# A change to a kernel

A Trainium2 kernel in raw Bass. Each change is traced through the code before it is run; then its result is given, and at the end why.

## The inputs

From the reference program:

~~~python
D_MODEL = 1024
BATCH = 1
SEQ = 256
DEPTH = 2
RET_HEADS = 4
RET_QK_DIM = 128
RET_V_DIM = 256
MLSTM_HEADS = 4
MLSTM_QK_DIM = 128
MLSTM_V_DIM = 256
CONV_WIDTH = 4
CHUNK = 128
D_FF = -(-8 * D_MODEL // (3 * 256)) * 256
ROPE_BASE = 10000.0
NORM_EPS = 1e-5
DEEPNORM_ALPHA = (2 * DEPTH) ** 0.25
DEEPNORM_BETA = (8 * DEPTH) ** -0.25
RET_QK = RET_HEADS * RET_QK_DIM
RET_V = RET_HEADS * RET_V_DIM
ML_QK = MLSTM_HEADS * MLSTM_QK_DIM
ML_V = MLSTM_HEADS * MLSTM_V_DIM
IN_SIZES = (RET_QK, RET_QK, RET_V, RET_V, 2 * ML_QK, ML_V, ML_V, MLSTM_HEADS, MLSTM_HEADS, D_MODEL, D_MODEL)
IN_BETA = (1.0, 1.0, DEEPNORM_BETA, 1.0, 1.0, DEEPNORM_BETA, 1.0, 1.0, 1.0, 1.0, 1.0)
IN_OFFSETS = tuple(int(o) for o in np.cumsum(IN_SIZES)[:-1])
D_IN = int(sum(IN_SIZES))
HEAD_DIM = 64
D_MIX = D_MODEL
N_HEADS_TOTAL = D_MIX // HEAD_DIM
N_HEADS_DIL = N_HEADS_TOTAL // 2
N_LRU_BLOCKS = N_HEADS_TOTAL // 4
N_HEADS_SB = N_HEADS_TOTAL // 4
W_DIL = N_HEADS_DIL * HEAD_DIM
def setup_inputs(seed=0):
    out = dict(first_inputs(seed))
    for name, value in second_inputs(seed + 1).items():
        if name != "x":
            out[name + "_2"] = value
    return out
def setup_inputs(seed=0):
    import zlib
    import numpy as np
    out = dict(_drawn_inputs(seed))
    spreads = {}
    factors = {'b_merge': 8.0,
     'conv_b': 8.0,
     'ret_norm_g': 8.0,
     'mlstm_norm_g': 8.0,
     'norm_gain_2': 4.582,
     'conv_b_2': 3.469,
     'gate_a_b_2': 33.561,
     'gate_x_b_2': 22.343}
    for name, (base, spread) in spreads.items():
        noise = np.random.default_rng([zlib.crc32(name.encode()), seed]).standard_normal(out[name].shape)
        drawn = base * np.exp(spread * noise) if base else spread * noise
        out[name] = __import__('jax').numpy.asarray(drawn.astype(out[name].dtype))
    for name, factor in factors.items():
        out[name] = (out[name] * factor).astype(out[name].dtype)
    return out
~~~

## The kernel

This version passes the check below. Parts that the changes do not touch are left out, as marked.

~~~python
from contextlib import ExitStack
import numpy as np
import concourse.bass as bass
from concourse import mybir
F32 = mybir.dt.float32
F32R = mybir.dt.float32r
ALU = mybir.AluOpType
ACT = mybir.ActivationFunctionType
AX = mybir.AxisListType
P = 128
S = 256
D = 1024
DEPTH = 2
H = 4
DV = 256
# ... lines 16 to 23 left out
LINE = 64
# ... lines 25 to 41 left out
def constants():
# ... lines 43 to 51 left out
    dec = np.where(rel[None] >= 0, np.exp(lg[:, None, None] * np.maximum(rel, 0)[None]), 0.0) * 128.0 ** -0.5
# ... lines 53 to 77 left out
def units_of(A):
    out = []
    def cols(w, c0, n, skew=0):
# ... lines 81 to 153 left out
def tables(units):
    at, end, half, n, h, u = {}, {}, {}, 0, 0, 0
    for l in range(DEPTH):
        for name in B1:
            at[name, l], n = n, n + 1
            u += 1 if name == "gate" else 5 if (name, l) == ("mv0", 0) else 6 if name in ("dn0", "dn1") else 2
            end[name, l] = u
            if name in ("out1", "ff0", "ff1", "dn1") or (l == 1 and name in ("mv0", "mv1")):
# ... lines 162 to 185 left out
def program(nc, A, out):
# ... lines 187 to 193 left out
    top = ExitStack()
    with top:
        def sb(name, shape, dt=F32, ctx=top):
            return ctx.enter_context(nc.sbuf_tensor(name, shape, dt))
        def sem(name):
            return top.enter_context(nc.semaphore(name))
        cst = sb("cst", [P, NCST])
        par = sb("par", [P, DEPTH, NPAR])
        pick = sb("pick", [P, 8], F32R)
        sb("gap_par", [P, 40])
        raw = [sb(f"raw{i}", [P, KU * 512]) for i in range(RAW)]
        wh = [sb(f"wh{i}", [P, KU * 512 + LINE], F32R) for i in range(RING)]
        wl = [sb(f"wl{i}", [P, KU * 512 + LINE], F32R) for i in range(RING)]
        X = sb("X", [P, 2, D])
        xh = sb("xh", [P, 8, S], F32R)
        xl = sb("xl", [P, 8, S], F32R)
        rows2 = sb("rows2", [P, D])
        small = sb("small", [P, 256])
        hb = sb("hb", [P, DEPTH, 16])
        ls = sb("ls", [P, 8, 4])
        areas = ExitStack()
        with areas:
            a1 = lambda n, s, d=F32: sb(n, s, d, areas)
            mqk = a1("mqk", [P, 8, S])
            mv = a1("mv", [P, 2, H, 258])
            a1("gap", [P, LINE - 16])
            rqT = a1("rqT", [P, H, S])
            rkT = a1("rkT", [P, H, S])
            rv = a1("rv", [P, 2, D])
            hml = a1("hml", [P, 2, D])
            hret = a1("hret", [P, 2, D])
            ga = a1("ga", [P, 8, S])
# ... lines 226 to 231 stand in the diff
            orh, orl = a2("orh", [P, 8, S]), a2("orl", [P, 8, S])
            mxh, mxl = a2("mxh", [P, 8, S]), a2("mxl", [P, 8, S])
        with ExitStack() as areas:
            a3 = lambda n, s, d=F32R: sb(n, s, d, areas)
            hdh, hdl = a3("hdh", [P, 22, S]), a3("hdl", [P, 22, S])
        with ExitStack() as areas:
            sb("pad1", [P, 14400], F32, areas)
            rows = sb("rows", [P, 2, D], F32, areas)
        with ExitStack() as areas:
            sb("pad3", [P, 14400 + 2 * S], F32, areas)
            msplit = sb("msplit", [P, S], F32R, areas)
        with ExitStack() as areas:
            a4 = lambda n, s, d=F32: sb(n, s, d, areas)
# ... lines 245 to 253 left out
            zz = a4("zz", [P, H, 384])
            tp = [a4(f"tp{i}", [P, 384]) for i in range(5)]
        with ExitStack() as areas:
            sb("pad6", [P, 14848], F32, areas)
            gw = sb("gw", [P, 4, P], F32, areas)
        with ExitStack() as areas:
            sb("pad2", [P, 4096], F32, areas)
            ee = sb("ee", [P, H, 384], F32, areas)
        with ExitStack() as areas:
            sb("pad4", [P, 4096], F32, areas)
            eel = sb("eel", [P, H, 384], F32R, areas)
            below, ones = sb("below", [P, P], F32R, areas), sb("ones", [P, P], F32R, areas)
            sb("pad5", [P, 256], F32, areas)
            eeh = sb("eeh", [P, H, 384], F32R, areas)
        ps = [top.enter_context(nc.psum_tensor(f"ps{i}", [P, 512], F32)) for i in range(8)]
        s_raw = [sem(f"s_raw{i}") for i in range(RAW)]
        s_first = [sem(f"s_first{u}") for u in range(HEAD)]
        s_hi, s_lo, s_used, s_half = sem("s_hi"), sem("s_lo"), sem("s_used"), sem("s_half")
        s_free = [sem(f"s_free{i}") for i in range(4)]
        s_fill = [sem(f"s_fill{i}") for i in range(4)]
        s_drain = [sem(f"s_drain{i}") for i in range(4)]
        s_cst, s_par, s_x, s_warm, s_gw, s_row, s_row2, s_out, s_last = (
            sem(n) for n in ("s_cst", "s_par", "s_x", "s_warm", "s_gw", "s_row", "s_row2", "s_out", "s_last"))
        s_xT = [sem(f"s_xT{q}") for q in range(3)]
        s_xh, s_xl, s_xn, s_rm = sem("s_xh"), sem("s_xl"), sem("s_xn"), sem("s_rm")
# ... lines 279 to 286 stand in the diff
            sem("s_mixed"), sem("s_mixh"), sem("s_mix"), sem("s_gate"), sem("s_ffm"), sem("s_hidh"), sem("s_hid"), sem("s_hbias"))
        s_rope, s_den, s_prob, s_silu, s_yraw, s_yh, s_y = (
            sem("s_rope"), sem("s_den"), sem("s_prob"), sem("s_silu"), sem("s_yraw"), sem("s_yh"), sem("s_y"))
        s_ln, s_tail, s_stick, s_conv2, s_lra, s_lre, s_lrv, s_lrs = (
            sem("s_ln"), sem("s_tail"), sem("s_stick"), sem("s_conv2"), sem("s_lra"), sem("s_lre"), sem("s_lrv"), sem("s_lrs"))
        def C(name, a=0, b=None, rows_=P):
            o, n = CST[name]
            return cst[0:rows_, o + a:o + (n if b is None else b)]
# ... lines 295 to 297 left out
        ident = C("ident")
# ... lines 299 to 301 left out
        tok_half = lambda t: slice(P * t, P * t + P)
        col_half = lambda c: slice(512 * c, 512 * c + 512)
        def main(name, l):
            g = AT[name, l]
            return ps[2 * (g % 2)], ps[2 * (g % 2) + 1]
# ... lines 307 to 333 left out
        negM, tri = C("negm"), C("ptri")
        dall = hret[:, :, :].rearrange("p t c -> p (t c)")
        dd_of = lambda h: dall[:, 384 * h:384 * h + 384]
# ... lines 337 to 350 left out
        early = rv[:, :, :].rearrange("p t c -> p (t c)"), hret[:, :, :].rearrange("p t c -> p (t c)")
# ... lines 352 to 356 left out
        def sync(sp):
            for u in range(NU):
# ... lines 359 to 370 left out
                if u == 7:
                    sp.dma_start(cst[:, :], A["cst"]).then_inc(s_cst, 16)
                if u == 18:
                    sp.dma_start(X[:, :, :], A["x"].rearrange("(t p) c -> p t c", p=P)).then_inc(s_x, 16)
            for t in range(2):
                for c in range(2):
# ... lines 377 to 380 left out
                    sp.dma_start(out[P * t:P * t + P, col_half(c)], xn(t)[:, col_half(c)]).then_inc(s_out, 16)
            sp.wait_ge(s_out, 64)
        def gpsimd(pool):
            def power(o, in_, n, before, v, after):
                pool.wait_ge(before, v)
                pool.tensor_tensor(o, in_, C("mhalf", 0, n), ALU.pow).then_inc(after, 1)
# ... lines 387 to 390 left out
            pool.wait_ge(s_cst, 16)
# ... lines 392 to 417 left out
        def tensor(pe):
# ... lines 419 to 424 left out
            def mm(o, a, b, start):
                return pe.matmul(o, a, b, start=start, stop=False, skip_group_check=True)
# ... lines 427 to 525 left out
            def pair(a, b, l, ready, after, third, fifth):
                unit = [take() for _ in range(3)]
                for t in range(2):
                    bank = open_bank(a, l, t)
                    half_k(t, bank, xh, xl, ready, 0, unit[0], False)
                    half_k(t, bank, xh, xl, ready, KU, unit[1], True)
                    if t == 1:
                        third()
                    half_k(t, open_bank(b, l, t), xh, xl, ready, 0, unit[2], False, after if t == 0 else None)
                last = take()
                for t in range(2):
                    half_k(t, main(b, l)[t], xh, xl, ready, KU, last, True)
                    if t == 0:
                        fifth()
            def turn_x(l, tag, t, v, src, seen, q):
                bank, fill = open_aux(f"{tag}{t}{q}", l)
                pe.wait_ge(seen, v + 2 * t + q + 1)
                for g in range(4):
                    r = pe.transpose(bank[:, tok_half(g)], src[:, P * (4 * q + g):P * (4 * q + g) + P], ident)
                r.then_inc(fill, 1)
            def gate(l):
# ... lines 547 to 549 left out
                for k in range(nk):
                    both = wh[u % RING][:, P * k:P * k + P]
                    mm(bank[:, 0:S], both, xh[:, k, :], k == 0)
                    r = mm(bank[:, 0:S], both, xl[:, k, :], False)
                r.then_inc(s_used, 1)
            def gate_turn(l):
                bank, fill = open_aux("gt", l)
                if l == 0:
                    pe.wait_ge(s_cst, 16)
                main_done("gate", l, 0)
                for t in range(2):
                    r = mm(bank[:, 8 * t:8 * t + 8], g8[:, tok_half(t)], C("fold"), t == 0)
                r.then_inc(fill, 1)
            def gate_sums(l):
                bank, fill = open_aux("gm", l)
                pe.wait_ge(s_logf, l + 1)
                for t in range(2):
                    mm(bank[:, tok_half(t)], irep[:, tok_half(t)], ident, t == 0)
                mm(bank[:, 0:S], frep[:, 0:P], tri, False)
                mm(bank[:, P:S], frep[:, P:S], tri[:, 0:P], False).then_inc(fill, 1)
                bank, fill = open_aux("gb", l)
                mm(bank[:, 0:4], tri[:, 0:P], fcol[:, 0, :], True)
                mm(bank[:, 4:8], tri[:, P:S], fcol[:, 0, :], False)
                mm(bank[:, 4:8], tri[:, 0:P], fcol[:, 1, :], False).then_inc(fill, 1)
            def gate_floor(l):
                bank = aux("gb", l)[0]
                pe.wait_ge(s_gcol, l + 1)
                for t in range(2):
                    r = mm(bank[:, 4 * t:4 * t + 4], msplit[:, tok_half(t)], pick[:, 0:4], False)
# ... lines 579 to 582 left out
            def ml_scores(l, h):
                bank, fill = open_aux(f"s{h}", l)
                pe.wait_ge(s_mqk, l + 1)
                mm(bank[:, 0:S], mqk[:, 4 + h, 0:P], mqk[:, h, :], True)
                mm(bank[:, S:S + P], mqk[:, 4 + h, P:S], mqk[:, h, P:S], False).then_inc(fill, 1)
            def ml_values(l, h, t):
                bank, fill = open_aux(f"v{h}{t}", l)
                if t == 0:
                    aux_done(f"s{h}", l)
                if h == 0 and t == 0:
                    main_done("mv1", l, 0)
# ... lines 594 to 600 stand in the diff
                if h == 0:
                    pe.wait_ge(s_rot, 4 * l + 4)
                mm(bank[:, 0:S], rkT[:, h, 0:P], rqT[:, h, :], True)
                mm(bank[:, S:S + P], rkT[:, h, P:S], rqT[:, h, P:S], False).then_inc(fill, 1)
            def ret_values(l, h):
                bank, fill = open_aux(f"rp{h}", l)
# ... lines 607 to 616 stand in the diff
                if kp == 0:
                    pe.wait_ge(s_gated, seen)
                for k2 in range(2):
                    for t in range(2):
                        k = 2 * kp + k2
                        r = pe.transpose(bank[:, S * k2 + P * t:S * k2 + P * t + P], src[:, t, tok_half(k)], ident)
                r.then_inc(fill, 1)
# ... lines 624 to 641 left out
            def hidden_turn(l, j, t):
                bank, fill = open_aux(f"f{j}{t}", l)
                main_done(f"ff{j}", l, t)
                for k in range(2):
                    r = pe.transpose(bank[:, tok_half(k)], tmp[2 + t][:, tok_half(k)], ident)
# ... lines 647 to 654 left out
            nothing = lambda: None
            pe.wait_ge(s_warm, 1)
            for n in range(5):
                mm(ps[7][:, 0:S], gb[:, 0, 0:P], gb[:, 0, :], n == 0)
            for l in range(DEPTH):
                xw = x_whole(2 * l)
                one = lambda name, lh, ll, ready, mode, nu=2: group(SIDE1, steps, name, l, nu, lh, ll, ready, mode)
                if l == 0:
                    one("mv0", xh, xl, xw, "tok", 5)
                    one("mv1", xh, xl, xw, "tok")
                else:
                    pair("mv0", "mv1", l, x_part(2), lambda q: turn_x(0, "xb", 1, 4, X[:, 1, :], s_xn, q), nothing, nothing)
                gate(l)
                one("mqk0", xh, xl, xw, "col")
                one("mqk1", xh, xl, xw, "col")
                for name in ("rv0", "rv1"):
# ... lines 671 to 681 left out
                pair("ff0", "ff1", l, x_part(2 * l + 1), lambda q: turn_x(l, "xa", 1, 8 * l, X[:, 1, :], s_xn, q),
# ... lines 683 to 698 left out
            def dil_scores(l, pr):
# ... lines 700 to 702 left out
                for hh in range(2):
# ... lines 704 to 706 left out
                    mm(bank[:, P:P + S], q_[:, P:S], k_[:, :], False).then_inc(fill, 1)
# ... lines 708 to 725 left out
            def stick_scores(l, g):
                for h in (2 * g, 2 * g + 1):
# ... lines 728 to 734 left out
                    mm(bank[:, S:S + P], k_[:, P:S], q_[:, P:S], False).then_inc(fill, 1)
# ... lines 736 to 828 left out
            for l in range(DEPTH):
                tag, at = ("xb", 1) if l == 0 else ("2x", 0)
                one = lambda name, mode: group(SIDE2, steps2, name, l, 2, xh, xl, x_whole(4 + l), mode)
                pair("q", "k", l, x_part(4 + l), lambda q: turn_x(at, tag, 1, 4 * l, xn(1), s_rm, q), nothing, nothing)
# ... lines 833 to 837 left out
                project(l, nothing if l == DEPTH - 1 else lambda: [turn_x(0, "2x", 0, 4, xn(0), s_rm, q) for q in range(2)])
            assert use == NU
        def scalar(act):
# ... lines 841 to 846 left out
            def highs(upto):
                nonlocal high
                while high < min(upto, NU):
# ... lines 850 to 854 left out
                    if units[u][1] == 8:
                        hi, _, src = gate_columns_of(u)
                        act.activation(hi, src, ACT.Copy).then_inc(s_hi, 1)
                    else:
                        act.activation(stretch(wh, u, 0, m), source(u)[:, 0:m], ACT.Copy).then_inc(s_hi, 1)
# ... lines 860 to 863 left out
            def own(r):
                nonlocal count
                count += 1
                r.then_inc(s_act, 1)
                act.wait_ge(s_act, count)
            def main_full(name, l, t=1):
                act.wait_ge(*done(name, l, t))
            def freed_by(name, l, t):
                return freed(name, l, t)[0]
# ... lines 873 to 884 left out
            def split_x(tag, l, t, v):
                for q in range(2):
                    bank, fill, drained, n = aux(f"{tag}{t}{q}", l)
                    act.wait_ge(fill, n + 1)
                    act.activation(xh[:, 4 * q:4 * q + 4, tok_half(t)], bank[:, :].rearrange("p (k t) -> p k t", k=4), ACT.Copy).then_inc(s_xh, 1)
            def nle():
                act.preload_act_table_set("natural_log_exp_and_others")
            def exp_set():
# ... lines 893 to 900 stand in the diff
            def floor_of_max(l):
                act.wait_ge(s_gbias, l + 1)
                bank, _, drained, _ = aux("gb", l)
                act.activation(gcol[:, 1, :, :], bank[:, 0:8].rearrange("p (t h) -> p t h", t=2), ACT.Exp).then_inc(drained, 1)
            def decay(l, h):
                _, _, drained, n = aux(f"d{h}", l)
                act.wait_ge(drained, n + 1)
                act.activation(dd_of(h), dd_of(h), ACT.Exp).then_inc(s_dec, 1)
            def conv_bias(l, i, j):
                if j == 0:
                    name, o0 = f"mqk{i}", PAR["convw"][0] + 16 * i
                    main_full(name, l)
                    banks = main(name, l)
# ... lines 914 to 916 left out
                    r.then_inc(s_conv, 1)
            def silu_qk(l):
                act.preload_act_table_set("silu_and_others")
                free, v = freed("mqk1", l, 1)
                act.wait_ge(free, v + 1)
                act.activation(mqk[:, :, :], mqk[:, :, :], ACT.Silu).then_inc(s_mqk, 1)
            def ml_values(l, h, t):
                bank, _, drained, _ = aux(f"v{h}{t}", l)
                k = 2 * h + t
                act.wait_ge(s_vstat, 8 * l + k + 1)
                act.activation(small[:, 160 + k:161 + k], bank[:, 256:257], ACT.Abs)
                act.activation(hml[:, t, DV * h:DV * h + DV], bank[:, 0:256], ACT.Copy).then_inc(drained, 1)
# ... lines 929 to 935 stand in the diff
                    bank = main("r" + which, l)[b]
                    if which == "k":
                        act.wait_ge(s_rot, 4 * l + b + 1)
                    act.activation(tmp[3 + b][0:64, :], bank[64:P, :], ACT.Copy)
                    act.activation(tmp[3 + b][64:P, :], bank[0:64, :], ACT.Copy).then_inc(s_swap, 1)
            def ret_values(l, h):
                bank, _, drained, _ = aux(f"rp{h}", l)
                act.wait_ge(s_rstat, 4 * l + h + 1)
                act.activation(hret[:, :, DV * h:DV * h + DV], bank[:, :].rearrange("p (t d) -> p t d", t=2), ACT.Copy).then_inc(drained, 1)
            def merge_gate(l, dst, name, b0, o0):
                main_full(name, l)
                banks = main(name, l)
                if l == 0:
                    act.wait_ge(s_hbias, 1)
                for j in range(4):
                    r = act.activation(dst[:, b0 + j, :], banks[j // 2][:, S * (j % 2):S * (j % 2) + S], ACT.Tanh,
                                       bias=hb[:, l, o0 + b0 + j:o0 + b0 + j + 1], scale=0.5)
                    if j % 2 == 1:
                        r.then_inc(freed_by(name, l, j // 2), 1)
            def out_gate(l, i):
                name = ("rg0", "rg1", "mo0", "mo1")[i]
                main_full(name, l)
                for t in range(2):
                    if i:
                        act.wait_ge(s_gated, 8 * l + 2 * (i - 1) + t + 1)
                    bank, free = main(name, l)[t], freed_by(name, l, t)
                    if i < 2:
                        act.activation(tmp[t][:, :], bank[:, :], ACT.Silu).then_inc(free, 1)
                    else:
                        act.activation(tmp[t][:, :], bank[:, :], ACT.Tanh, scale=0.5).then_inc(free, 1)
            def spread(l, tag, kp, dst, gain):
                bank, fill, _, n = aux(f"{tag}{kp}", l)
                act.wait_ge(fill, n + 1)
                for k2 in range(2):
                    k = 2 * kp + k2
                    r = act.activation(dst[:, k, :], bank[:, S * k2:S * k2 + S], ACT.Copy, scale=R(gain, l, k, k + 1))
                r.then_inc(s_sph, 1)
            def mix_high(l, c):
                act.wait_ge(s_mixed, 2 * l + c + 1)
                act.activation(mxh[:, 4 * c:4 * c + 4, :], ga[:, 4 * c:4 * c + 4, :], ACT.Copy).then_inc(s_mixh, 1)
            def first_ff(l, j, t):
# ... lines 977 to 980 left out
                act.activation(tmp[t][:, 0:256], main(f"ff{j}", l)[t][:, 0:256], ACT.Silu).then_inc(s_gate, 1)
            def hidden_turn(l, j, t):
                bank, fill, drained, n = aux(f"f{j}{t}", l)
                act.wait_ge(fill, n + 1)
                act.activation(hdh[:, 2 * j:2 * j + 2, tok_half(t)], bank[:, 0:256].rearrange("p (k t) -> p k t", k=2), ACT.Copy).then_inc(s_hidh, 1)
            def hidden(l, j):
                name = f"ff{j}"
                main_full(name, l)
                a_, b_ = tmp[(2 * j) % 4], tmp[(2 * j + 1) % 4]
                if j >= 4:
                    act.wait_ge(s_hid, 9 * l + j - 3)
                act.activation(a_[:, :], main(name, l)[0][:, :], ACT.Silu).then_inc(freed_by(name, l, 0), 1)
                free, v = freed(name, l, 1)
                act.wait_ge(free, v + 1)
                act.activation(hdh[:, 2 * j:2 * j + 2, :].rearrange("p k t -> p (k t)"), b_[:, :], ACT.Copy).then_inc(s_hidh, 1)
            def squares(t, ready, value, rest):
                act.wait_ge(ready, value)
                act.activation(rest, X[:, t, 0:512], ACT.Square, scale=D ** -0.5, accum_out=st6[:, t, 0, 0:1]).then_inc(s_sq, 1)
# ... lines 999 to 1010 left out
            def pair(ev_a, ev_b, l, after, third, fifth):
                take(3)
                highs(use - 3 + RING)
                ev_a(0)
                after()
                ev_a(1)
                highs(use - 1 + RING)
                third()
                take()
                highs(use - 1 + RING)
                ev_b(0)
                fifth()
                ev_b(1)
            nle()
            for q, (k0, n) in enumerate(FIRST):
                act.wait_ge(s_xT[q], 16)
                act.activation(xh[:, k0:k0 + n, :], xT[:, k0:k0 + n, :], ACT.Copy).then_inc(s_xh, (1, 1, 2)[q])
# ... lines 1028 to 1034 left out
            nothing = lambda: None
# ... lines 1036 to 1074 left out
            def copy_q(l, t):
                main_full("q", l, t)
                act.activation(qk2[:, t, 0:8, :], main("q", l)[t][:, :].rearrange("p (h d) -> p h d", h=8), ACT.Copy,
                               scale=-0.125).then_inc(freed_by("q", l, t), 1)
            def copy_k(l, t):
                main_full("k", l, t)
                act.activation(qk2[:, t, 8:16, :], main("k", l)[t][:, :].rearrange("p (h d) -> p h d", h=8), ACT.Copy).then_inc(freed_by("k", l, t), 1)
            def rope_turn(l, c):
                for t in range(2):
                    bank, fill, drained, n = aux(f"2r{c}{t}", l)
                    act.wait_ge(fill, n + 1)
                    act.activation(qkT[:, 4 * c:4 * c + 4, tok_half(t)], bank[:, :].rearrange("p (g c) -> p g c", g=4), ACT.Copy).then_inc(drained, 1)
# ... lines 1087 to 1095 left out
            def dil_turn(l, pr):
                for hh in range(2):
                    bank, fill, drained, n = aux(f"2T{2 * pr + hh}", l)
                    act.wait_ge(fill, n + 1)
                    act.activation(probT[hh], bank[:, 0:384], ACT.Copy).then_inc(drained, 1)
            def y_high(k):
                act.activation(yh[:, k, :], sg2[:, k, :], ACT.Copy).then_inc(s_yh, 1)
# ... lines 1103 to 1106 left out
            def copy_av(l):
                main_full("av", l)
                for t in range(2):
                    act.activation(av[:, t, :], main("av", l)[t][:, :], ACT.Copy).then_inc(freed_by("av", l, t), 1)
# ... lines 1111 to 1116 left out
            def copy_cqk(l):
                main_full("cqk", l)
                for b in range(2):
                    act.activation(cqk[:, 2 * b:2 * b + 2, :].rearrange("p k t -> p (k t)"), main("cqk", l)[b][:, :], ACT.Copy).then_inc(
# ... lines 1121 to 1128 left out
            def stick_log(l):
                nle()
                for g in range(2):
                    act.activation(fe[g], fe[g], ACT.Ln, bias=C("ptri", 255, 256)).then_inc(s_ln, 1)
# ... lines 1133 to 1174 left out
            def stick_gate(l):
                main_full("cvg", l)
                bv, bg = main("cvg", l)
                act.activation(cv[:, :, :], bv[:, :].rearrange("p (t c) -> p t c", t=2), ACT.Copy).then_inc(freed_by("cvg", l, 0), 1)
# ... lines 1179 to 1182 left out
            for l in range(DEPTH):
# ... lines 1184 to 1203 left out
                for t in range(2):
# ... lines 1205 to 1210 left out
                    if end_of_all(l, t):
                        act.wait_ge(s_last, 1)
                        act.wait_ge(s_rms, 6)
                        act.activation(xn(t)[:, 0:512], xn(t)[:, 0:512], ACT.Copy, scale=rsd[:, t:t + 1]).then_inc(s_last, 1)
        def vector(dve):
# ... lines 1216 to 1222 left out
            def lows(upto):
                nonlocal low
                while low < min(upto, limit, NU):
# ... lines 1226 to 1229 left out
                    if n == 8:
                        hi, lo, src = gate_columns_of(u)
                        dve.tensor_tensor(lo, src, f32(hi), ALU.subtract).then_inc(s_lo, 2)
                    else:
                        dve.tensor_tensor(stretch(wl, u, a, nk * n), source(u)[:, a:nk * n], f32(stretch(wh, u, a, nk * n)),
                                          ALU.subtract).then_inc(s_lo, 1 if a else 2)
                    low += 1
            def first_half_low():
                nonlocal halved, limit
                u = low
                if u < high:
# ... lines 1241 to 1243 left out
                    dve.tensor_tensor(stretch(wl, u, 0, m), source(u)[:, 0:m], f32(stretch(wh, u, 0, m)), ALU.subtract).then_inc(s_lo, 1)
# ... lines 1245 to 1253 left out
            def own(r):
                nonlocal count
                count += 1
                r.then_inc(s_vec, 1)
                return count
            def after(n):
                dve.wait_ge(s_vec, n)
            def main_full(name, l, t=1):
                dve.wait_ge(*done(name, l, t))
            def freed_by(name, l, t):
                return freed(name, l, t)[0]
# ... lines 1265 to 1285 left out
            def log_series(f, e_, z, z2, s_, v, part):
                if part == 0:
                    dve.wait_ge(s_exp, v)
                    after(own(dve.tensor_scalar(z, e_, 2.0, None, ALU.add)))
# ... lines 1290 to 1292 left out
                    after(own(dve.tensor_scalar(s_, z2, 2.0 / 15, 2.0 / 13, ALU.mult, ALU.add)))
                for n in (11, 9) if part == 0 else (7, 5, 3):
                    after(own(dve.tensor_tensor(s_, s_, z2, ALU.mult)))
                    after(own(dve.tensor_scalar(s_, s_, 2.0 / n, None, ALU.add)))
                if part == 1:
                    after(own(dve.tensor_tensor(s_, s_, z2, ALU.mult)))
                    after(own(dve.tensor_scalar(s_, s_, 2.0, None, ALU.add)))
                    after(own(dve.tensor_tensor(s_, s_, z, ALU.mult)))
                    after(own(dve.scalar_tensor_tensor(out=f, in0=f, scalar=0.0, in1=s_, op0=ALU.min, op1=ALU.subtract)))
            def split_x(tag, l, t, v):
                for q in range(2):
                    bank, drained = aux_full(f"{tag}{t}{q}", l)
                    dve.wait_ge(s_xh, 4 * v + 2 * t + q + 1)
                    hi, lo = xh[:, 4 * q:4 * q + 4, tok_half(t)], xl[:, 4 * q:4 * q + 4, tok_half(t)]
                    dve.tensor_tensor(lo, bank[:, :].rearrange("p (k t) -> p k t", k=4), f32(hi), ALU.subtract).then_inc(drained, 1)
# ... lines 1308 to 1317 left out
            def running_max(l):
                bank, drained = aux_full("gm", l)
                after(own(dve.tensor_tensor_scan(mrow, bank[:, 0:S], C("negm"), 0.0, ALU.max, ALU.max)))
                after(own(dve.tensor_copy(msplit[:, :], mrow)))
                dve.tensor_tensor(msplit[64:P, :], mrow[64:P], f32(msplit[64:P, :]), ALU.subtract).then_inc(drained, 1)
                if l == 0:
                    own(dve.tensor_copy(pick[:, 0:4], C("pick")))
                bank, _ = aux_full("gb", l)
                dve.tensor_tensor(gcol[:, 0, :, :], icol, bank[:, 0:8].rearrange("p (t h) -> p t h", t=2), ALU.add).then_inc(s_gcol, 1)
            def decay(l, h):
                bank, drained = aux_full(f"d{h}", l)
                dve.wait_ge(s_gcol, l + 1)
                dd = dd_of(h)
                dve.scalar_tensor_tensor(out=dd[:, 0:S], in0=bank[:, 0:S], scalar=gcol[:, 0, 0, h:h + 1], in1=negM, op0=ALU.add, op1=ALU.min)
                dve.scalar_tensor_tensor(out=dd[:, S:S + P], in0=bank[:, P:S], scalar=gcol[:, 0, 1, h:h + 1], in1=negM[:, 0:P],
                                         op0=ALU.add, op1=ALU.min).then_inc(drained, 1)
            def conv_tap(l, i, j):
# ... lines 1335 to 1337 left out
                if j == 1:
                    dve.wait_ge(s_conv, 2 * l + i + 1)
                else:
                    after(count)
                for m in range(4):
                    o, x_ = mqk[:, 4 * i + m, s:S], main(name, l)[m // 2][:, S * (m % 2):S * (m % 2) + S - s]
                    r = dve.scalar_tensor_tensor(out=o, in0=x_, scalar=par[:, l, o0 + 4 * m + tap:o0 + 4 * m + tap + 1], in1=o,
                                                 op0=ALU.mult, op1=ALU.add)
                    if j == 3 and m % 2 == 1:
# ... lines 1347 to 1357 stand in the diff
                dve.bn_stats(small[:, 96 + 6 * k:102 + 6 * k], bank[:, 0:256]).then_inc(s_vstat, 1)
            def ml_variance(l):
                dve.wait_ge(s_vstat, 8 * l + 8)
                for k in range(8):
                    r = dve.bn_aggr(mva[:, k, :], small[:, 96 + 6 * k:102 + 6 * k])
                own(r)
                _, _, drained, n = aux("v31", l)
# ... lines 1365 to 1370 left out
                dve.tensor_scalar(mstd, mstd, LN_EPS, None, ALU.add).then_inc(s_mvar, 1)
            def ml_normal(l):
                dve.wait_ge(s_mstd, l + 1)
                after(own(dve.scalar_tensor_tensor(out=mstd, in0=mstd, scalar=0.5, in1=den8, op0=ALU.mult, op1=ALU.mult)))
                after(own(dve.scalar_tensor_tensor(out=mneg, in0=mva[:, :, 0], scalar=-1.0, in1=mstd, op0=ALU.mult, op1=ALU.mult)))
                for k in range(8):
                    o = hml[:, k % 2, DV * (k // 2):DV * (k // 2) + DV]
                    r = dve.tensor_scalar(o, o, mstd[:, k:k + 1], mneg[:, k:k + 1], ALU.mult, ALU.add)
                own(r)
            def rotate(l, which):
                name, dst = "r" + which, rqT if which == "q" else rkT
                cos, sin = (C(n).unsqueeze(1).broadcast_to([P, 2, S]) for n in ("cosr", "sinr"))
                for b in range(2):
                    o, other = dst[:, 2 * b:2 * b + 2, :], tmp[3 + b][:, :].rearrange("p (h t) -> p h t", h=2)
                    dve.wait_ge(s_swap, 4 * l + 2 * (which == "k") + b + 1)
                    dve.tensor_tensor(o, main(name, l)[b][:, :].rearrange("p (h t) -> p h t", h=2), cos, ALU.mult).then_inc(freed_by(name, l, b), 1)
                    after(own(dve.tensor_tensor(other, other, sin, ALU.mult)))
                    main_done(name, l, b)
# ... lines 1389 to 1397 stand in the diff
                    k = 2 * h + t
                    r = dve.bn_stats(small[:, 184 + 6 * k:190 + 6 * k], bank[:, DV * t:DV * t + DV])
                r.then_inc(s_rstat, 1)
            def ret_variance(l):
                dve.wait_ge(s_rstat, 4 * l + 4)
                for k in range(8):
                    r = dve.bn_aggr(rva[:, k, :], small[:, 184 + 6 * k:190 + 6 * k])
                after(own(r))
                dve.tensor_scalar(rstd8, rva[:, :, 1], LN_EPS, None, ALU.add).then_inc(s_rvar, 1)
            def ret_normal(l):
# ... lines 1408 to 1411 left out
                for k in range(8):
                    o = hret[:, k % 2, DV * (k // 2):DV * (k // 2) + DV]
                    r = dve.tensor_scalar(o, o, rstd8[:, k:k + 1], rneg[:, k:k + 1], ALU.mult, ALU.add)
                own(r)
            def out_gate(l, i):
                name = ("rg0", "rg1", "mo0", "mo1")[i]
                for t in range(2):
# ... lines 1419 to 1421 left out
                    o = (hret if i < 2 else hml)[:, t, col_half(i % 2)]
                    if i < 2:
                        dve.tensor_tensor(o, o, tmp[t][:, :], ALU.mult).then_inc(s_gated, 1)
                    else:
                        dve.scalar_tensor_tensor(out=o, in0=tmp[t][:, :], scalar=1.0, in1=o, op0=ALU.add, op1=ALU.mult).then_inc(s_gated, 1)
            def spread(l, tag, kp, hi, lo, gain, v):
                bank, drained = aux_full(f"{tag}{kp}", l)
                dve.wait_ge(s_sph, v)
                for k2 in range(2):
                    k = 2 * kp + k2
                    r = dve.scalar_tensor_tensor(out=lo[:, k, :], in0=bank[:, S * k2:S * k2 + S], scalar=R(gain, l, k, k + 1),
                                                 in1=f32(hi)[:, k, :], op0=ALU.mult, op1=ALU.subtract)
                r.then_inc(drained, 1)
            def merge(l, name, dst, c):
                main_full(name, l)
                for b in range(2):
                    o = dst[:, 4 * c + 2 * b:4 * c + 2 * b + 2, :].rearrange("p k t -> p (k t)")
                    dve.scalar_tensor_tensor(out=o, in0=o, scalar=1.0, in1=main(name, l)[b][:, :], op0=ALU.add,
                                             op1=ALU.mult).then_inc(freed_by(name, l, b), 1)
                if dst is gb:
# ... lines 1442 to 1444 left out
                    dve.tensor_tensor(o, o, o2, ALU.add).then_inc(s_mixed, 1)
                    dve.wait_ge(s_mixh, 2 * l + c + 1)
                    dve.tensor_tensor(mxl[:, 4 * c:4 * c + 4, :], o, f32(mxh[:, 4 * c:4 * c + 4, :]), ALU.subtract).then_inc(s_mix, 1)
            def residual(l, name, t, c, a):
                main_full(name, l, t)
                o = X[:, t, col_half(c)]
                dve.scalar_tensor_tensor(out=o, in0=o, scalar=a, in1=main(name, l)[t][:, :], op0=ALU.mult, op1=ALU.add).then_inc(
                    freed_by(name, l, t), 1)
# ... lines 1453 to 1462 left out
            def square_sum(x_, start_, sum_):
                return dve.tensor_tensor_reduce(x_[0], x_[1], x_[1], 1.0 / D, start_, ALU.mult, ALU.add, sum_)
            def mean_square(t, n, x_ready):
# ... lines 1466 to 1468 left out
                dve.tensor_tensor(rsd[:, t:t + 1], st6[:, t, 0, 0:1], rsd[:, t:t + 1], ALU.add).then_inc(s_ms, 1)
# ... lines 1470 to 1494 left out
            def normal(l, name, t, a, eps, n):
# ... lines 1496 to 1499 left out
                dve.tensor_scalar(rsd[:, t:t + 1], mv2[:, t, 1:2], eps, None, ALU.add).then_inc(s_var, 1)
# ... lines 1501 to 1505 left out
                for c in range(2):
                    after(count - 1 + c)
                    o = X[:, t, col_half(c)]
                    dve.scalar_tensor_tensor(out=o, in0=o, scalar=rsd[:, t:t + 1], in1=rows[:, 1, col_half(c)], op0=ALU.mult,
                                             op1=ALU.add).then_inc(s_xn, 1)
                if n == 4:
                    mean_square(t, t + 1, lambda: dve.wait_ge(s_xn, 12 + 2 * t + 2))
            def first_ff(l, j, t):
# ... lines 1514 to 1517 left out
                dve.tensor_tensor(tmp[2 + t][:, 0:256], tmp[t][:, 0:256], main(name, l)[t][:, 256:512], ALU.mult).then_inc(freed_by(name, l, t), 1)
            def hidden_turn(l, j, t):
                bank, drained = aux_full(f"f{j}{t}", l)
                dve.wait_ge(s_hidh, 13 * l + 2 * j + t + 1)
                hi, lo = hdh[:, 2 * j:2 * j + 2, tok_half(t)], hdl[:, 2 * j:2 * j + 2, tok_half(t)]
                dve.tensor_tensor(lo, bank[:, 0:256].rearrange("p (k t) -> p k t", k=2), f32(hi), ALU.subtract).then_inc(drained, 1)
            def hidden(l, j):
# ... lines 1525 to 1528 left out
                dve.tensor_tensor(b_[:, :], a_[:, :], main(name, l)[1][:, :], ALU.mult).then_inc(freed_by(name, l, 1), 1)
                dve.wait_ge(s_hidh, 13 * l + j + 3)
                flat2 = lambda a: a[:, 2 * j:2 * j + 2, :].rearrange("p k t -> p (k t)")
                dve.tensor_tensor(flat2(hdl), b_[:, :], f32(flat2(hdh)), ALU.subtract).then_inc(s_hid, 1)
# ... lines 1533 to 1558 left out
            def pair(ev_a, ev_b, l, turn, third, fifth):
                for i in range(3):
                    take()
                    lows(high)
                    highs(use - 1 - i + RING)
                ev_a(0)
                lows(high)
                turn()
                lift()
                lows(high)
                ev_a(1)
                lows(high)
                highs(use - 1 + RING)
                third()
                lows(high)
                take()
                lows(high)
                highs(use - 1 + RING)
                ev_b(0)
                fifth()
                lows(high)
                ev_b(1)
                lows(high)
# ... lines 1582 to 1593 left out
            for q, (k0, n) in enumerate(FIRST):
                dve.wait_ge(s_xh, (1, 2, 4)[q])
                dve.tensor_tensor(xl[:, k0:k0 + n, :], xT[:, k0:k0 + n, :], f32(xh[:, k0:k0 + n, :]), ALU.subtract).then_inc(s_xl, (1, 1, 2)[q])
                raise_high((2, 3, 4)[q])
                lows((2, 3, 4)[q])
            steps = {
                "gt": gate_columns, "lam": lambda_log, "ls1": lambda l: log_series(f8, *w8, l + 2, 0), "ls2": forget_log, "scan": running_max, "d": decay,
                "conv": conv_tap, "s": ml_scores, "v": ml_values, "hm1": ml_variance, "hm2": ml_normal,
                "rs": ret_scores, "rp": ret_values, "rn1": ret_variance, "rn2": ret_normal,
                "or": lambda l, kp: spread(l, "or", kp, orh, orl, "retg", 8 * l + kp + 1),
                "om": lambda l, kp: spread(l, "om", kp, omh, oml, "mlg", 8 * l + kp + 5), "f": hidden_turn,
            }
# ... lines 1606 to 1625 stand in the diff
                    one(name)
                for i, name in enumerate(("rg0", "rg1", "mo0", "mo1")):
                    one(name, lambda: out_gate(l, i))
                for c in range(2):
                    one(f"yr{c}", lambda: merge(l, f"yr{c}", ga, c))
                for c in range(2):
                    one(f"ym{c}", lambda: merge(l, f"ym{c}", gb, c))
                one("out0", lambda: first_columns(l, "out0", 2 * ALPHA))
                by_half("out1", l, 0, 2, lambda t: normal(l, "out1", t, 2 * ALPHA, 4 * LN_EPS, 2 * l + 1), lambda: split_x("xa", l, 0, 2 * l + 1))
                pair(lambda t: first_ff(l, 0, t), lambda t: first_ff(l, 1, t), l, lambda: split_x("xa", l, 1, 2 * l + 1),
# ... lines 1636 to 1639 left out
                by_half("dn1", l, 4 - l, 2 + l, lambda t: normal(l, "dn1", t, ALPHA, LN_EPS, 2 * l + 2), lambda: split_x("xb", l, 0, 2 * l + 2))
            def rope(l):
                main_done("k", l, 1)
                x1, x2 = qk2[:, :, :, 0:8], qk2[:, :, :, 8:16]
                c_ = C("c2").rearrange("p (t c) -> p t c", t=2).unsqueeze(2).broadcast_to([P, 2, 16, 8])
                s_ = C("s2").rearrange("p (t c) -> p t c", t=2).unsqueeze(2).broadcast_to([P, 2, 16, 8])
# ... lines 1646 to 1650 left out
                dve.tensor_tensor(x1, q4[0], q4[1], ALU.subtract)
                dve.tensor_tensor(x2, q4[2], q4[3], ALU.add).then_inc(s_rope, 1)
            def dil_scores(l, pr):
                for h in (2 * pr, 2 * pr + 1):
                    bank, drained = aux_full(f"2S{h}", l)
                    for t, (a, z) in enumerate(spans):
                        r = dve.tensor_tensor_reduce(tp[h % 4][:, a:z], bank[:, a:z], C("lnc", a, z), 1.0, 3.0e38, ALU.add, ALU.min,
# ... lines 1658 to 1666 left out
            def y_out(l, k, src, raised):
# ... lines 1668 to 1670 left out
                dve.tensor_tensor(yl[:, k, :], v, f32(yh[:, k, :]), ALU.subtract).then_inc(s_y, 1)
# ... lines 1672 to 1674 left out
            def silu_end(l, name, b, k, n):
                dve.wait_ge(s_silu, 4 * l + n)
                v = sg2[:, k:k + 2, :].rearrange("p k t -> p (k t)")
                dve.scalar_tensor_tensor(out=v, in0=v, scalar=1.0, in1=main(name, l)[b][:, :], op0=ALU.add, op1=ALU.mult).then_inc(
                    freed_by(name, l, b), 1)
# ... lines 1680 to 1683 left out
            def stick_scores(l, g):
                for h in (2 * g, 2 * g + 1):
                    bank, drained = aux_full(f"2c{h}", l)
                    dve.scalar_tensor_tensor(out=zz[:, h, :], in0=bank[:, 0:384], scalar=0.125, in1=C("negs"), op0=ALU.mult,
                                             op1=ALU.add).then_inc(drained, 1)
            def stick_tail(l, g):
                dve.wait_ge(s_ln, 2 * l + g + 1)
                hi, lo = ([a[:, 2 * g:2 * g + 2, :].rearrange("p h c -> p (h c)") for a in (eeh, eel)])
# ... lines 1692 to 1696 left out
                dve.tensor_tensor(lo, fe[g], f32(hi), ALU.subtract).then_inc(s_tail, 1)
            def stick_sums(l, g):
                for h in (2 * g, 2 * g + 1):
                    bank, drained = aux_full(f"2k{h}", l)
                    dve.tensor_tensor(zz[:, h, :], zz[:, h, :], bank[:, 0:384], ALU.subtract).then_inc(drained, 1)
# ... lines 1702 to 1704 left out
            def lru_in(l):
# ... lines 1706 to 1714 left out
                r.then_inc(freed_by("b", l, 0), 1)
# ... lines 1716 to 1830 left out
~~~

## The check

Each version is built for the chip and then run in the instruction-level simulator with its race detector on. The run must end, and the outputs must be finite and agree with the reference within bounds. A version can fail by a data race, a semaphore race, a deadlock, NaN or inf, wrong values, a read of memory that it has not written, or a refusal by the build. The simulator fills memory that was never written with NaN and refuses most reads of bytes that still belong to an earlier tile.

## Change 1, to the kernel above

~~~diff
--- before.py
+++ after.py
@@ -226,6 +226,20 @@
             gb = a1("gb", [P, 8, S])
             tmp = [a1(f"tmp{i}", [P, 512]) for i in range(5)]
         with ExitStack() as areas:
+            sb("pad7", [P, 2048], F32, areas)
+            mvh = sb("mvh", [P, 2, H, 258], F32R, areas)
+            sb("pad8", [P, LINE - 16], F32, areas)
+            ddh = sb("ddh", [P, H, 512], F32R, areas)
+            rvh = sb("rvh", [P, 2, D], F32R, areas)
+            sb("pad9", [P, 2048], F32, areas)
+            ddl = sb("ddl", [P, H, 384], F32R, areas)
+            sb("pad10", [P, 512], F32, areas)
+            mvl = sb("mvl", [P, 2, H, DV], F32R, areas)
+            rvl = sb("rvl", [P, 2, D], F32R, areas)
+            rdh = [sb(f"rdh{i}", [P, 512], F32R, areas) for i in range(2)]
+            sb("pad11", [P, 512], F32, areas)
+            rdl = [sb(f"rdl{i}", [P, 512], F32R, areas) for i in range(2)]
+        with ExitStack() as areas:
             a2 = lambda n, s, d=F32R: sb(n, s, d, areas)
             omh, oml = a2("omh", [P, 8, S]), a2("oml", [P, 8, S])
             a2("pad", [P, LINE])
@@ -279,8 +293,8 @@
         s_var, s_rstd, s_sq, s_ms, s_rms = sem("s_var"), sem("s_rstd"), sem("s_sq"), sem("s_ms"), sem("s_rms")
         s_vec, s_act = sem("s_vec"), sem("s_act")
         s_abs, s_exp, s_logf, s_gcol, s_gbias = sem("s_abs"), sem("s_exp"), sem("s_logf"), sem("s_gcol"), sem("s_gbias")
-        s_dec, s_conv, s_mqk, s_vstat, s_mvar, s_mstd = (
-            sem("s_dec"), sem("s_conv"), sem("s_mqk"), sem("s_vstat"), sem("s_mvar"), sem("s_mstd"))
+        s_mvh, s_rvh, s_dec, s_conv, s_mqk, s_vstat, s_mvar, s_mstd = (
+            sem("s_mvh"), sem("s_rvh"), sem("s_dec"), sem("s_conv"), sem("s_mqk"), sem("s_vstat"), sem("s_mvar"), sem("s_mstd"))
         s_swap, s_rot, s_rstat, s_rvar, s_rsd, s_gated, s_sph = (
             sem("s_swap"), sem("s_rot"), sem("s_rstat"), sem("s_rvar"), sem("s_rsd"), sem("s_gated"), sem("s_sph"))
         s_mixed, s_mixh, s_mix, s_gate, s_ffm, s_hidh, s_hid, s_hbias = (
@@ -594,7 +608,9 @@
                     main_done("mv1", l, 1)
                 for s in range(t + 1):
                     o = P * t if s == 0 else S
-                    r = pe.matmul(bank[:, 0:257], dd_of(h)[:, o:o + P], mv[:, s, h, 0:257], start=(s == 0), stop=(s == t))
+                    mm(bank[:, 0:258], ddh[:, h, o:o + P], mvh[:, s, h, :], s == 0)
+                    mm(bank[:, 0:258], ddl[:, h, o:o + P], mvh[:, s, h, :], False)
+                    r = mm(bank[:, 0:DV], ddh[:, h, o:o + P], mvl[:, s, h, :], False)
                 r.then_inc(fill, 1)
             def ret_scores(l, h):
                 bank, fill = open_aux(f"rs{h}", l)
@@ -607,10 +623,14 @@
                 aux_done(f"rs{h}", l)
                 if h == 0:
                     main_done("rv1", l, 1)
+                hi, lo, cols = rdh[h % 2], rdl[h % 2], slice(DV * h, DV * h + DV)
                 for t in range(2):
                     for s in range(t + 1):
                         o = P * t if s == 0 else S
-                        r = mm(bank[:, DV * t:DV * t + DV], tmp[3 + h % 2][:, o:o + P], rv[:, s, DV * h:DV * h + DV], t == 0)
+                        out_ = bank[:, DV * t:DV * t + DV]
+                        mm(out_, hi[:, o:o + P], rvh[:, s, cols], t == 0)
+                        mm(out_, lo[:, o:o + P], rvh[:, s, cols], False)
+                        r = mm(out_, hi[:, o:o + P], rvl[:, s, cols], False)
                 r.then_inc(fill, 1)
             def turn_gated(l, tag, kp, src, seen):
                 bank, fill = open_aux(f"{tag}{kp}", l)
@@ -893,8 +913,8 @@
                 act.preload_act_table_set("exp_and_others")
             def copy_mv(l, t, c):
                 main_full(f"mv{c}", l, t)
-                act.activation(mv[:, t, 2 * c:2 * c + 2, 0:256], main(f"mv{c}", l)[t][:, :].rearrange("p (h d) -> p h d", h=2),
-                               ACT.Copy).then_inc(freed_by(f"mv{c}", l, t), 1)
+                act.activation(mvh[:, t, 2 * c:2 * c + 2, 0:DV], main(f"mv{c}", l)[t][:, :].rearrange("p (h d) -> p h d", h=2),
+                               ACT.Copy).then_inc(s_mvh, 1)
             def exp_of_abs(v):
                 act.wait_ge(s_abs, v)
                 act.activation(ls[:, 1, :] if v == 1 else small[:, 96:104], ls[:, 1, :] if v == 1 else small[:, 96:104], ACT.Exp).then_inc(s_exp, 1)
@@ -929,7 +949,7 @@
             def copy_rv(l, c):
                 main_full(f"rv{c}", l)
                 for t in range(2):
-                    act.activation(rv[:, t, col_half(c)], main(f"rv{c}", l)[t][:, :], ACT.Copy).then_inc(freed_by(f"rv{c}", l, t), 1)
+                    act.activation(rvh[:, t, col_half(c)], main(f"rv{c}", l)[t][:, :], ACT.Copy).then_inc(s_rvh, 1)
             def swap(l, which):
                 main_full("r" + which, l)
                 for b in range(2):
@@ -1347,11 +1367,23 @@
                         r.then_inc(freed_by(name, l, m // 2), 1)
                 if j < 3:
                     own(r)
+            def mv_low(l, t, c):
+                dve.wait_ge(s_mvh, 4 * l + 2 * c + t + 1)
+                cols = slice(2 * c, 2 * c + 2)
+                dve.tensor_tensor(mvl[:, t, cols, :], main(f"mv{c}", l)[t][:, :].rearrange("p (h d) -> p h d", h=2),
+                                  f32(mvh[:, t, cols, 0:DV]), ALU.subtract).then_inc(freed_by(f"mv{c}", l, t), 1)
+            def rv_low(l, c):
+                for t in range(2):
+                    dve.wait_ge(s_rvh, 4 * l + 2 * c + t + 1)
+                    dve.tensor_tensor(rvl[:, t, col_half(c)], main(f"rv{c}", l)[t][:, :], f32(rvh[:, t, col_half(c)]),
+                                      ALU.subtract).then_inc(freed_by(f"rv{c}", l, t), 1)
             def ml_scores(l, h):
                 bank, drained = aux_full(f"s{h}", l)
                 dve.wait_ge(s_dec, 4 * l + h + 1)
-                dve.scalar_tensor_tensor(out=dd_of(h), in0=bank[:, 0:384], scalar=128.0 ** -0.5, in1=dd_of(h), op0=ALU.mult,
-                                         op1=ALU.mult).then_inc(drained, 1)
+                dd, hi = dd_of(h), ddh[:, h, 0:384]
+                after(own(dve.scalar_tensor_tensor(out=dd, in0=bank[:, 0:384], scalar=128.0 ** -0.5, in1=dd, op0=ALU.mult, op1=ALU.mult)))
+                after(own(dve.tensor_copy(hi, dd)))
+                dve.tensor_tensor(ddl[:, h, :], dd, f32(hi), ALU.subtract).then_inc(drained, 1)
             def ml_values(l, h, t):
                 bank, _ = aux_full(f"v{h}{t}", l)
                 k = 2 * h + t
@@ -1389,9 +1421,11 @@
                     dve.tensor_tensor(o, o, other, ALU.add).then_inc(s_rot, 1)
             def ret_scores(l, h):
                 bank, drained = aux_full(f"rs{h}", l)
-                dd, dec = tmp[3 + h % 2], C("dec", S * h, S * h + S)
+                dd, dec, hi = tmp[3 + h % 2][:, 0:384], C("dec", S * h, S * h + S), rdh[h % 2][:, 0:384]
                 dve.tensor_tensor(dd[:, 0:S], bank[:, 0:S], dec, ALU.mult)
-                dve.tensor_tensor(dd[:, S:S + P], bank[:, S:S + P], dec[:, 0:P], ALU.mult).then_inc(drained, 1)
+                after(own(dve.tensor_tensor(dd[:, S:S + P], bank[:, S:S + P], dec[:, 0:P], ALU.mult)))
+                after(own(dve.tensor_copy(hi, dd)))
+                dve.tensor_tensor(rdl[h % 2][:, 0:384], dd, f32(hi), ALU.subtract).then_inc(drained, 1)
             def ret_values(l, h):
                 bank, _ = aux_full(f"rp{h}", l)
                 for t in range(2):
@@ -1606,20 +1640,22 @@
             nothing = lambda *_: None
             for l in range(DEPTH):
                 one = lambda name, evac=None, nu=2: group(SIDE1, name, l, nu, evac)
-                dve.memset(mv[:, :, :, 256:258], 1.0)
+                dve.tensor_scalar(mvh[:, :, :, DV:DV + 2], C("ident", 0, 16).rearrange("p (t h c) -> p t h c", t=2, h=H), 0.0, 1.0, ALU.mult, ALU.add)
                 if l == 0:
-                    one("mv0", None, 5)
-                    one("mv1")
+                    one("mv0", lambda: [mv_low(l, t, 0) for t in range(2)], 5)
+                    one("mv1", lambda: [mv_low(l, t, 1) for t in range(2)])
                     before_layers()
                 else:
-                    pair(nothing, nothing, l, lambda: split_x("xb", 0, 1, 2), nothing, nothing)
+                    pair(lambda t: mv_low(l, t, 0), lambda t: mv_low(l, t, 1), l, lambda: split_x("xb", 0, 1, 2), nothing, nothing)
                 take()
                 lows(high)
                 highs(use - 1 + RING)
                 main_full("gate", l)
                 dve.tensor_scalar(g8, main("gate", l)[0][:, 0:S], R("bif", l), None, ALU.add).then_inc(freed_by("gate", l, 0), 1)
-                for name in ("mqk0", "mqk1", "rv0", "rv1"):
+                for name in ("mqk0", "mqk1"):
                     one(name)
+                for c in range(2):
+                    one(f"rv{c}", lambda: rv_low(l, c))
                 one("rq", lambda: rotate(l, "q"))
                 one("rk", lambda: rotate(l, "k"))
                 for name in ("ga0", "ga1", "gb0", "gb1"):
~~~

### Trace

1. The hunks in order.
 - Hunk 1: overlay allocation of mvh, ddh, rvh, ddl, mvl, rvl, rdh[0..1] and rdl[0..1], with pads between them.
 - Hunk 2: semaphores s_mvh and s_rvh.
 - Hunk 3: PE `ml_values`, three products per s, output 258 or 256 columns.
 - Hunk 4: PE `ret_values`, three products from rdh, rdl, rvh, rvl.
 - Hunk 5: ACT `copy_mv` writes mvh and increments s_mvh instead of freeing the bank.
 - Hunk 6: ACT `copy_rv` does the same with rvh and s_rvh.
 - Hunk 7: DVE gains `mv_low` and `rv_low`; `ml_scores` makes ddh and ddl.
 - Hunk 8: DVE `ret_scores` makes rdh and rdl.
 - Hunk 9: the ones columns come from `tensor_scalar` on `C("ident", 0, 16)`; groups mv and rv get DVE evacuations.

2. Overlay offsets, in 4-byte words from the start of the area.
 - Old: mqk 0..2048, mv 2048..4112, gap to 4160, rqT 4160..5184, rkT 5184..6208, rv 6208..8256, hml 8256..10304, hret 10304..12352, ga 12352..14400, gb 14400..16448, tmp0 16448, tmp1 16960, tmp2 17472, tmp3 17984, tmp4 18496..19008.
 - New: mvh 2048..4112 (mv), ddh 4160..6208 (rqT and rkT), rvh 6208..8256 (rv), ddl 10304..11840 (the bytes of `dd_of(h)`), mvl 12352..14400 (ga), rvl 14400..16448 (gb), rdh 16448..17472 (tmp0, tmp1), rdl 17984..19008 (tmp3, tmp4).
 - The end, 19008, equals the old end, so no space is added. The fault candidates are lifetimes.

3. Semaphore counts for mv. ACT increments s_mvh by one per call of `copy_mv(l, t, c)`. DVE waits for `4 * l + 2 * c + t + 1`: l=0 gives 1, 2 (c=0), then 3, 4; l=1 gives 5, 6, 7, 8. This matches ACT calling c=0 with t=0,1 and then c=1 with t=0,1. The bank's free increment moves to DVE, whose subtraction reads the bank after ACT's read. PE waits on that count through `main_done("mv1", l, 1)`. The counts close, and two engines do not read the bank together.

4. The same for rv. `copy_rv` increments s_rvh once per t, and `rv_low` waits for `4 * l + 2 * c + t + 1`. Can ACT be reading bank t=1 while DVE reads bank t=0? Yes, but `main` gives two separate ps tensors. Each is a 512-word fp32 tensor, one whole 2 KiB bank, so the accesses are in different banks. Closed.

5. PE `ml_values`. For t=1 and s=0, o=128; for s=1, o=256; both ddh slices lie below 384. `mm` passes `start` true only for the first product, and the next two accumulate. The outputs 0:258 and 0:256 stay in one bank. Column 256 receives hi*1 + lo*1, the denominator sum. mvl has no ones columns, and none are needed. The stop flag is gone, but the Trainium skill, in the PSUM page, states that `last_mm` has no observable effect. Shapes are even and within 512. Closed.

6. DVE `ml_scores`. dd is written and waited for by `after(own(...))`; hi is copied and waited for; then ddl, over the same bytes as dd, receives dd minus hi. Input and output cover the same elements at the same addresses, so there is no shifted overlap. `drained` rises on the last instruction, and PE waits for it through `aux_done(f"s{h}", l)`. Each read after write has its semaphore, which the VectorE page requires. Closed.

7. DVE `ret_scores`. The 0:256 product carries no increment and the 256:384 product does. Both are on VectorE, whose queue the Trainium skill calls strict FIFO. The wait on the second therefore precedes the copy, with one DVE operation between the first write and that copy. rdl is in place over tmp3 and tmp4. Heads h and h+2 share rdh[h % 2], as they already shared tmp[3 + h % 2]. DVE's own `ret_values(l, h)` calls `aux_full(f"rp{h}", l)` on head h's results. Whether it comes before `ret_scores(l, h + 2)` depends on SIDE1, which is left out.

8. Lifetimes against other tenants.
 - ddh lies over rqT and rkT. `rotate` writes rqT in group rq with waits only on s_swap, the bank and DVE's own s_vec. Safety needs v11 to be consumed before `rotate` writes rqT, and v31 before it writes rkT. The order is in SIDE1, left out.
 - mvl lies over ga, which `merge_gate` overwrites in ga0 after waiting only for the main bank. rvl lies over gb in the same way. Again SIDE1 decides.
 - rv_low c=1, t=0 writes 14912..15424, and msplit sits at 14400 + 512 = 14912..15168. The d steps must be over by then. SIDE1 decides.
 - rdh lies over tmp0 and tmp1, which ACT's `out_gate` i=0 writes with no wait on PE. SIDE1 decides.
 None of these can be closed or followed to a failure from the printed lines.

9. The ones columns. mvh[:, :, :, 256:258] has 2*4*2 = 16 elements, and the source has 16, rearranged to the same shape. The old instruction was `dve.memset(mv[:, :, :, 256:258], 1.0)`, which read nothing. The new one reads cst. Who writes cst, and does DVE wait for it?
 - Writer: `if u == 7: sp.dma_start(cst[:, :], A["cst"]).then_inc(s_cst, 16)`, issued at sync's eighth unit.
 - Printed waits on s_cst: `pool.wait_ge(s_cst, 16)` on Pool, and `pe.wait_ge(s_cst, 16)` in `gate_turn` when l == 0. The second comes after the mv groups and cannot help here.
 - DVE's position: the instruction is the first in the `for l in range(DEPTH)` body, before `one("mv0", ...)` and before `before_layers()`. Just before the loop stand the `steps` table and the FIRST loop.
 - The waits of FIRST are s_xh at 1, 2 and 4, plus those inside `lows((2, 3, 4)[q])`. ACT produces s_xh after `act.wait_ge(s_xT[q], 16)`, a different DMA.

10. Could those waits order cst indirectly? FIRST ends at `lows(4)`, so it concerns units 0 to 3 at most, all issued before u == 7. The DMA page says completion is not FIFO per issuing engine and that the completion semaphore is the ordering available. `s_cst` at 16 proves that cst has landed, and no printed DVE wait before this line has it. Lines 1216 to 1222 and 1582 to 1593 are left out and could hold one, but no printed line shows it, and the old code printed here needed no constant on DVE at this point.

11. The effect, if no wait exists. The DVE read of cst[:, ident 0:16] is unordered with the DMA write of the same bytes. Since cst is requested behind eight weight units while DVE needs only the first few, the read probably comes first. It would see fill NaN, and NaN * 0 + 1 is NaN, which enters the denominator column. The multiplication by zero does not protect it. The race detector has the unordered pair whichever access comes first in time.

12. At l=1 the same instruction is harmless as to cst, because `running_max` and the other l=0 steps already used constants. Its write of mvh comes after DVE consumed all l=0 v banks in `bn_stats` and, for oml and hdh, which lie over the same bytes later in l=0, after `residual` waited for PE's last dn1 increment. Closed.

13. Ranking. First met and best supported is the unordered read of cst by the new `tensor_scalar` at l=0, against the DMA issued at u == 7. NaN in the ones columns is its consequence. After it come the overlays of ga, gb, rqT, msplit and tmp0/tmp1, whose safety rests on the unseen SIDE1. The counts, shapes and splits are sound. The forecast is a data race on cst, with the reservation that left-out DVE lines might contain the wait.

Verdict before the run: it fails with a data race (chance of passing: 30 in 100).

### Result

The version read memory that it had not written, or went out of bounds.

~~~text
RuntimeError: Attempt to read data for sbuf tensor cst (id: 6) accessed memory that's uninitialized
~~~

## Trying a fix

Steps 9 to 11 found it: the message's `cst` is what `C("ident", 0, 16)` reads ahead of `s_cst`. The id 6 only identifies the tensor. As a `tensor_scalar`, the repair needs landed, finite input; `xh` qualifies after FIRST's waits.

~~~diff
--- before.py
+++ after.py
@@ -1641,5 +1641,5 @@
             for l in range(DEPTH):
                 one = lambda name, evac=None, nu=2: group(SIDE1, name, l, nu, evac)
-                dve.tensor_scalar(mvh[:, :, :, DV:DV + 2], C("ident", 0, 16).rearrange("p (t h c) -> p t h c", t=2, h=H), 0.0, 1.0, ALU.mult, ALU.add)
+                dve.tensor_scalar(mvh[:, :, :, DV:DV + 2], f32(xh[:, 0, 0:16].rearrange("p (t h c) -> p t h c", t=2, h=H)), 0.0, 1.0, ALU.mult, ALU.add)
                 if l == 0:
                     one("mv0", lambda: [mv_low(l, t, 0) for t in range(2)], 5)
~~~

At l=0 the FIRST loop has waited for `s_xh`, so the 16 finite values of `xh` are ordered and give exact ones. At l=1 they lie in token half 0, for which `split_x("xb", 0, 0, 2)` likely waited. Later ACT writes of these bytes of `xh` depend on later DVE normalisation. No count or space changes. The main remaining risk is a second fault in the overlays, whose order rests on the left-out SIDE1. Chance of passing: 62 in 100.

The patched version passed the check.

The run confirms that reading `xh` removes the early `cst` read and that the later overlays pass this check; the patched version was not run on a chip. It cures the fault without a new wait and gives up nothing. The values of `FIRST` and the body of `by_half` are left out, so that DVE's waits cover `xh[:, 0, 0:16]` at l=0 and at l=1 is inferred from the printed lines and borne out only by the passing run.

## Why change 1 failed

Step 10 gives the deciding point: `s_cst` at 16 is the proof that `cst` has landed, and a wait for it on Pool or PE does not by itself hold DVE back. The Trainium skill's DMA page makes the full completion semaphore the ordering available. The stated check adds that unwritten bytes may as a rule not be read, so multiplying by 0.0 does not excuse the operand.

Before the change these lines were protected by their form: the memset had no input. The patched input has a writer, the ACT copy in FIRST, and DVE has waited for its `s_xh` before the loop.

On a chip the order is missing as well. Finite stale words would still give 0·x + 1 = 1, while stale NaN or Inf would spoil the denominator columns. Which words would lie there is not settled (not run).

The trace in hindsight. Steps 9 and 10 reached the cause. Step 11 then said "the read probably comes first" and drew the wrong classification from it: "The race detector has the unordered pair whichever access comes first in time". It assumed that the detector reports before the memory check.

The result shows the order: at l=0 the read came before the data, and the failure met first was the uninitialised read, not a race report. The same step let a NaN be read and computed with, although the read itself is refused.

Step 13 repeated the mistake by ranking the race first and NaN as its consequence. The overlays that steps 8 and 13 list as further risks stand unchanged in the patched version, so this check found no fault in them. Step 8 misstates two waits: `merge_gate` also waits for `s_hbias` at l == 0, and `out_gate` i=0 does wait on PE, for the bank of `rg0`, through `main_full(name, l)`. What it lacks is a wait that names PE's reads of rdh, so the order in SIDE1 still decides. The offsets of step 2 and the counts of steps 3 and 4 recount correctly.

To carry over. When a write-only fill such as a memset becomes an instruction with a tensor input, find that input's writer and check that the read is ordered after it, by a wait on the reading engine, through a chain of waits that ends there or, for a writer on the same engine, by an explicit drain. If nothing orders the two and the read is likely to run before the only load, forecast an uninitialised read rather than a race report.
